# A change to a kernel

A Trainium2 kernel in Tile. Each change is traced through the code before it is run; then its result is given, and at the end why.

## The inputs

From the reference program:

~~~python
D_MODEL = 1024
BATCH = 1
SEQ = 512
DEPTH = 2
N_MIXERS = 3
GLA_HEADS = 4
GLA_DK = D_MODEL // 2 // GLA_HEADS
GLA_DV = D_MODEL // GLA_HEADS
GLA_RANK = 16
GLA_NORMALIZER = 16.0
GLA_CHUNK = 64
GLA_IN = 2 * GLA_HEADS * GLA_DK + 2 * GLA_HEADS * GLA_DV + GLA_RANK
GDN_HEADS = 8
GDN_DK = D_MODEL // GDN_HEADS
GDN_DV = D_MODEL // GDN_HEADS
GDN_CONV = 4
GDN_CHUNK = 64
GDN_CONV_CH = 2 * GDN_HEADS * GDN_DK + GDN_HEADS * GDN_DV
GDN_IN = GDN_CONV_CH + GDN_HEADS * GDN_DV + 2 * GDN_HEADS
SG_WIDTH = D_MODEL
SG_GROUPS = 8
SG_CHUNK = 128
D_FF = ((8 * D_MODEL // 3 + 127) // 128) * 128
FFN_CONV = 3
LN_EPS = 1e-5
RMS_EPS = 1e-6
ALPHA = (2 * DEPTH) ** 0.25
BETA = (8 * DEPTH) ** -0.25
N_GLA_LAYERS = len(range(0, DEPTH, N_MIXERS))
N_GDN_LAYERS = len(range(1, DEPTH, N_MIXERS))
N_SGU_LAYERS = len(range(2, DEPTH, N_MIXERS))
kernel_name = "hybrid_gla_gdn_sgu_convffn_deepnorm"
~~~

The reference program's inputs, by name, type and shape:

~~~text
x: float32 [1, 512, 1024]
gla_w_in: float32 [1, 1024, 3088]
gla_w_gk2: float32 [1, 16, 512]
gla_b_gk: float32 [1, 512]
gla_norm_w: float32 [1, 256]
gla_w_out: float32 [1, 1024, 1024]
gdn_w_in: float32 [1, 1024, 4112]
gdn_conv_w: float32 [1, 4, 3072]
gdn_a_log: float32 [1, 8]
gdn_dt_bias: float32 [1, 8]
gdn_norm_w: float32 [1, 128]
gdn_w_out: float32 [1, 1024, 1024]
sg_w_in: float32 [0, 1024, 2048]
sg_ln_g: float32 [0, 1024]
sg_ln_b: float32 [0, 1024]
sg_w_sp: float32 [0, 8, 128, 128]
sg_b_sp: float32 [0, 8, 128]
sg_w_out: float32 [0, 1024, 1024]
ffn_w_in: float32 [2, 1024, 5632]
ffn_conv_w: float32 [2, 3, 5632]
ffn_w_out: float32 [2, 2816, 1024]
ln_g: float32 [2, 2, 1024]
ln_b: float32 [2, 2, 1024]
~~~

## The kernel

This version passes the check below. Parts that the changes do not touch are left out, as marked.

~~~python
from contextlib import ExitStack
import concourse.bass as bass
import concourse.tile as tile
from concourse import mybir
from concourse.masks import make_identity
from concourse._compat import with_exitstack
F32 = mybir.dt.float32
F32R = mybir.dt.float32r
I32 = mybir.dt.int32
U8 = mybir.dt.uint8
AF = mybir.ActivationFunctionType
ALU = mybir.AluOpType
P = 128
D = 1024
S = 512
# ... lines 16 to 37 left out
LN_EPS = 1e-5
# ... lines 39 to 69 left out
class Trunk:
    def __init__(self, ctx, tc):
# ... lines 72 to 82 left out
        self.sp = ec(tc.tile_pool(name="small", bufs=4))
# ... lines 84 to 88 left out
        self.ident = self.keep([P, P], "ident")
        ones = self.keep([P, 32], "one")
        self.one, self.warm, self.eps = (ones[:, i:i + 1] for i in range(3))
        nc.gpsimd.memset(ones, 1.0)
        make_identity(nc, self.ident)
        nc.gpsimd.memset(self.eps, LN_EPS)
# ... lines 95 to 114 left out
        self.after = ()
# ... lines 116 to 139 left out
    def small(self, shape, s, dt=F32, bufs=None):
        return self.sp.tile(shape, dt, name=self.uid(s), tag=s, bufs=bufs)
    def own(self, shape, s, dt=F32):
        return self.mp.tile(shape, dt, name=self.uid(s), tag=s, bufs=1)
    def keep(self, shape, s, dt=F32):
        return self.cp.tile(shape, dt, name=self.uid(s), tag=s)
# ... lines 146 to 173 left out
    def mm(self, out, a, b, start=True, stop=True, joined=False):
# ... lines 175 to 179 left out
        if self.pin:
            self.tc.keep_in_program_order(t)
# ... lines 182 to 191 left out
    def tr(self, out, a, n=P):
        self.clk += 0.11
        t = self.nc.tensor.transpose(out, a, self.ident[:n, :n])
        if self.pin:
            self.tc.keep_in_program_order(t)
        return t
    def tr4(self, out, a, after=None):
# ... lines 199 to 225 left out
        for name, quarter, _, _ in FOLD:
# ... lines 227 to 230 left out
        for name, _, _ in GATED:
# ... lines 232 to 236 left out
    def issue(self, item):
# ... lines 238 to 248 left out
        if item[0] == "fm":
# ... lines 250 to 255 left out
            else:
# ... lines 257 to 263 left out
                if self.issued:
                    for load in self.late:
                        load()
        else:
            _, w, row, n, col, _ = item
            used = n * S
            self.load = nc.sync.dma_start(
# ... lines 271 to 324 left out
    def fold_load(self, group, quarter, i):
# ... lines 326 to 330 left out
        load = self.nc.sync.dma_start(t[:, :n * S].rearrange("p (j f) -> p j f", j=n),
                                      self.fold_rows(group, quarter, i))
        if group["f0"] == 0:
            self.behind(load, self.gb_load)
        group[quarter, i] = t
    def fold_sum(self, group, name, i):
# ... lines 337 to 341 left out
        if src:
            self.nc.gpsimd.dma_start(out, group[src, i][:, cols], accum_op=ALU.add)
        else:
            self.nc.gpsimd.dma_start(out.rearrange("p (j f) -> p j f", f=S), self.fold_rows(group, "b21", i),
                                     accum_op=ALU.add)
# ... lines 347 to 374 left out
    def issue_gated(self, group, name, i):
# ... lines 376 to 389 left out
        if added:
            nc.gpsimd.dma_start(t.rearrange("p (j f) -> p j f", j=2), self.gated_rows(group, added, i),
                                accum_op=ALU.add)
# ... lines 393 to 452 left out
                        self.mm(banks[i][:, :256], ws[i][half][part][:, blk(c)],
                                (self.xh, self.xl)[low][:, 4 * half + c, :256],
                                half + n + c == 0, half == 1 and n == 2 and c == 3)
                    if half == 0 and n == 0:
                        self.arrive(i)
                self.pump()
    def fm_items(self, items):
        start = 0 if all(self.is_set(("x", tb)) for tb in range(NTB)) else HALVES[self.spilled]
        first = items[:start]
        ws, banks = [], []
        for turn, half in enumerate((0, 1) if first else ()):
            self.wait(("x", 2 * half), ("x", 2 * half + 1))
            early = 2 if self.pin and not turn else 0
            for i, f in enumerate(first):
                if not turn:
                    ws.append(self.weight())
                    banks.append(self.psum("fm"))
                if i >= early:
                    self.fm_mms(banks[i], ws[i], half * 256, half * 256 + 256)
                elif i == early - 1:
                    self.open_items(banks, ws)
                if turn:
                    self.spend()
                    f(banks[i])
        for f in items[start:]:
            w = self.weight()
            ps = self.psum("fm")
            self.fm_mms(ps, w, 0, S)
            self.spend()
            f(ps)
    def tm_terms(self, ps, ah, al, wh, wl, first, last, joined=False):
        self.mm(ps, ah, wh, first, False, joined)
        self.mm(ps, ah, wl, False, False, joined)
        self.mm(ps, al, wh, False, last, joined)
    def tm_half(self, a, n, tail, done, slots=False, pieces=1):
        npair = (n + 1) // 2
        ps = [[self.psum("tm") for _ in range(pieces if tb == NTB - 1 else 1)] for tb in range(NTB)]
        def terms(tb, cp, w, piece=None):
            for i in range(len(ps[tb])) if piece is None else (piece,):
                cols = blk(i, S // len(ps[tb]))
                for j in range(min(2, n - 2 * cp)):
                    c = 2 * cp + j
                    self.tm_terms(ps[tb][i][:, cols], *a(c, tb), *(t[:, cols] for t in w[j]), c == 0, c == n - 1)
            self.pump()
        for cp in range(npair - tail):
            w = self.weight()
            for tb in range(NTB):
                terms(tb, cp, w)
            self.spend()
        ws = [self.weight() for _ in range(tail)]
        for tb in range(NTB):
            m = len(ps[tb])
            for piece in range(m):
                for i in range(tail):
                    terms(tb, npair - tail + i, ws[i], piece)
                    if tb == NTB - 1 and not slots:
                        self.spend()
                if m == 1:
                    done(tb, ps[tb][0])
                else:
                    done(tb, ps[tb][piece], piece, blk(piece, S // m))
    def out_proj(self, a, n, first, final, pieces=1):
        nc = self.nc
        self.st = [None] * NTB
        for hf in range(2):
            def done(tb, ps, piece=None, cols=slice(0, S), hf=hf):
                h, ps = self.h[tb][hf][:, cols], ps[:, cols]
                if first:
                    self.wait(("h", tb, hf))
                    nc.vector.scalar_tensor_tensor(h, h, ALPHA, ps, ALU.mult, ALU.add)
                else:
                    nc.vector.tensor_add(h, h, ps)
                self.vec(0.7, self.clk + 0.4)
                if final is not None:
                    if hf == 0:
                        self.st[tb] = self.small([P, 1 + (pieces if tb == NTB - 1 else 1), 6], f"ln_st{pieces}")
                    nc.vector.bn_stats(self.st[tb][:, hf + (piece or 0), :], h)
                    self.vec(0.7)
                    if hf == 1 and piece in (None, pieces - 1):
                        self.spawn(final(tb))
                        self.pump()
            last = hf == 1 and final is not None
            if last:
                self.sqrt_table()
                self.look = TAIL + WB
            self.tm_half(a, n, TAIL if last else 1, done, last, pieces if last else 1)
        self.look = LOOKAHEAD
    def out_rows(self, a, n, final, pieces):
        nc = self.nc
        self.sqrt_table()
        npair = (n + 1) // 2
        ws = []
        self.st = [None] * NTB
        for tb in range(NTB):
            for hf in range(2):
                if 2 * tb + hf > 2:
                    self.after = self.slotted[0], stats
                    self.look = min(WB, 2 * tb + hf - 2)
                    self.prefetch()
                    self.after = ()
                m = pieces if tb == NTB - 1 and hf else 1
                ps = [self.psum("tm") for _ in range(m)]
                while len(ws) < npair * (hf + 1):
                    self.look = 2 * npair - len(ws) - 1
                    ws.append(self.weight())
                w = [t for item in ws[npair * hf:npair * (hf + 1)] for t in item]
                if hf == 0:
                    self.st[tb] = self.small([P, 1 + (pieces if tb == NTB - 1 else 1), 6], f"ln_st{pieces}")
                for i in range(m):
                    cols = blk(i, S // m)
                    for c in range(n):
                        self.tm_terms(ps[i][:, cols], *a(c, tb), *(t[:, cols] for t in w[c]), c == 0, c == n - 1)
                        if c % 2:
                            self.pump()
                    h = self.h[tb][hf][:, cols]
                    nc.vector.tensor_add(h, h, ps[i][:, cols])
                    stats = nc.vector.bn_stats(self.st[tb][:, hf + i, :], h)
                    self.vec(1.4, self.clk + 0.4)
                    if hf and m > 1 and not i:
                        self.weighted(tb, cols)
            if m > 1:
                self.centred(cols.start)
            self.spawn(final(tb))
            self.pump()
        self.look = LOOKAHEAD
    def weighted(self, tb, cols):
        nc, gb = self.nc, self.ln_gb()
        t = self.slot("diag")
        self.minus, self.diag = t[:, :P], t[:, P:2 * P]
        nc.scalar.mul(self.minus, self.ident, -1.0)
        self.early = []
        for hf, part in ((0, slice(0, S)), (1, cols)):
            h = self.h[tb][hf][:, part]
            nc.vector.tensor_mul(h, h, gb[hf][:, part])
            self.early.append((h, gb[hf][:, part]))
    def centred(self, n):
        last = self.traced
        self.sums = []
        for h, _ in self.early:
            ps = self.psum("mid")[:, :h.shape[1]]
            self.behind(self.mm(ps, self.ident, h, True, False), last)
            self.sums.append(ps)
    def exp_ln_table(self):
        load = self.nc.scalar.preload_act_table_set("natural_log_exp_and_others")
        self.tc.keep_in_program_order(load)
        self.table(load)
    def behind(self, ins, other):
        self.tc.add_manual_dep(
            ins.ins, other.ins.name,
            mybir.DependencyInfo(mybir.DependencyClass.NoSync, mybir.DependencyReason.DATA), reason="order")
    def table(self, ins):
        if self.tabled is not None:
            self.behind(ins, self.tabled)
        self.tabled = ins
    def split_out(self, dst_h, dst_l, src):
        return self.nc.scalar.copy(dst_h, src), self.nc.vector.tensor_sub(dst_l, src, dst_h)
    def opening(self, *parts):
        if self.first is not None:
            for ins, other in zip(parts, self.first):
                self.behind(ins, other)
        self.first = parts
    def rsqrt(self, y, x, n):
        nc = self.nc
        t = self.small([P, n], f"rs_t{n}", bufs=2)
        yi = y.bitcast(I32)
        nc.vector.tensor_single_scalar(yi, x.bitcast(I32), 1, op=ALU.logical_shift_right)
        nc.vector.tensor_scalar(yi, yi, -1.0, float(0x5F3759DF), op0=ALU.mult, op1=ALU.add)
        nc.vector.tensor_scalar_mul(x, x, -0.5)
        for _ in range(3):
            nc.vector.tensor_mul(t, y, x)
            nc.vector.tensor_mul(t, t, y)
            nc.vector.scalar_tensor_tensor(y, t, 1.5, y, ALU.add, ALU.mult)
    def columns(self, specs):
        tiles, loads = [], []
        for rows, n, dst in sorted(specs, key=lambda t: -t[1]):
            at = next((i for i, used in enumerate(tiles) if used + n <= P), None)
            if at is None:
                at = len(tiles)
                tiles.append(0)
            loads.append((rows, n, dst, at, tiles[at]))
            tiles[at] += n
        t = self.slot("rows")
        for rows, n, dst, i, r in loads:
            self.nc.gpsimd.dma_start(t[r:r + n, blk(i)], rows)
        def turn():
            ps = self.psum("cols")
            for i, n in enumerate(tiles):
                self.tr(ps[:, i * P:i * P + n], t[:n, blk(i)], n)
            for _, n, dst, i, r in loads:
                self.nc.vector.tensor_copy(dst, ps[:, i * P + r:i * P + r + n])
        return turn
    def columns_late(self):
        self.turn_columns = self.columns(self.specs)
        yield 0.0
    def x_part(self, tb, hf):
        ps = self.psum("xT")
        self.tr4(ps, self.h[tb][hf])
        xs = (slice(None), slice(4 * hf, 4 * hf + 4), blk(tb))
        parts = self.split_out(self.xh[xs], self.xl[xs], c4(ps))
        if hf:
            self.set(("x", tb))
        return parts
    def load_x(self, x):
        nc = self.nc
        self.h = [[self.resid("h") for _ in range(2)] for _ in range(NTB)]
        def load(tb, hf):
            nc.sync.dma_start(self.h[tb][hf], x[blk(tb), blk(hf, S)])
            self.set(("h", tb, hf))
        for tb in range(2):
            load(tb, 0)
        self.arriving = load
        self.look = 2
        self.prefetch()
        self.look = 0
        self.tc.keep_in_program_order(nc.scalar.copy(self.warm, self.one))
        ps = self.psum("warm")
        ones = self.one.to_broadcast([P, S])
        for n in (S, S, 64):
            self.tc.keep_in_program_order(
                nc.tensor.matmul(ps[:, :n], ones[:, :P], ones[:, :n], start=True, stop=True))
        split = lambda i: self.pieces[i]()
        piece = split(0)
        first = self.x_part(0, 0)
        second = self.x_part(1, 0)
        self.behind(first[0], piece[0])
        self.behind(second[0], first[0])
        self.behind(second[1], first[1])
        self.behind(piece[1], second[1])
        self.first = (second[0], piece[1])
        self.opening(*split(2))
        def arrive(i):
            self.opening(*self.x_part(i, 1))
            self.opening(*split(2 * i + 1))
            if i:
                self.look = 1
                self.prefetch()
                for tb in range(2, NTB):
                    for hf in range(2):
                        load(tb, hf)
                self.look = LOOKAHEAD
                self.prefetch()
        self.arrive = arrive
        for tb in range(2):
            self.set(("x", tb))
        def second():
            for tb in range(2, NTB):
                for hf in range(2):
                    self.last = self.x_part(tb, hf)
                yield 1.2
        self.spawn(second(), 7.0)
    def ln_consts(self, g, b):
        self.lg, self.lb = self.keep([P, 4 * NC], "lg"), self.keep([P, 4 * NC], "lb")
        self.keep([P, 24], "pad")
        self.specs = [(w.rearrange("i j (c p) -> (i j c) p", p=P), 4 * NC, t)
                      for w, t in ((g, self.lg), (b, self.lb))]
    def ln_begin(self, li, g, b):
        self.li = li
        self.gb = None
        self.gb_rows = (g, b)
        for tb in range(NTB):
            self.flags.pop(("x", tb), None)
    def ln_gb(self, room=None):
        if self.gb is None:
            self.gb = []
            for src in self.gb_rows:
                for hf in range(2):
                    t = room.pop(0) if room else self.slot("gb")
                    self.gb_load = self.nc.sync.dma_start(t, src[blk(hf, S)].partition_broadcast(P))
                    self.gb.append(t)
        return self.gb
    def sqrt_table(self):
        load = self.nc.scalar.preload_act_table_set("sqrt_and_others")
        self.tc.keep_in_program_order(load)
        self.table(load)
    def ln_stats(self, tb, center=None):
        nc = self.nc
        mv = self.small([P, 2], "ln_mv")
        nc.vector.bn_aggr(mv, self.st[tb])
        root = self.small([P, 1], "ln_root")
        self.table(nc.scalar.activation(root, mv[:, 1:2], AF.Sqrt, bias=self.eps))
        hv = self.small([P, 1], "ln_var")
        nc.vector.tensor_scalar(hv, mv[:, 1:2], LN_EPS, -0.5, op0=ALU.add, op1=ALU.mult)
        if center is not None:
            center(mv)
        rs, t = self.small([P, 1], "ln_rs"), self.small([P, 1], "ln_t")
        nc.vector.reciprocal(rs, root)
        nc.vector.scalar_tensor_tensor(t, rs, hv, rs, ALU.mult, ALU.mult)
        nc.vector.scalar_tensor_tensor(rs, t, 1.5, rs, ALU.add, ALU.mult)
        self.vec(1.4)
        return mv, rs
    def ln(self, tb, spill=False):
        nc = self.nc
        li, h = self.li, self.h[tb]
        for hf in range(2):
            self.flags.pop(("h", tb, hf))
        mv, rs = self.ln_stats(tb)
        nb = self.small([P, 1], "ln_nb")
        nc.vector.scalar_tensor_tensor(nb, mv[:, 0:1], -1.0, rs, ALU.mult, ALU.mult)
        nc.scalar.activation(h[1], h[1], AF.Identity, bias=nb, scale=rs)
        nc.vector.tensor_scalar(h[0], h[0], mv[:, 0:1], rs, op0=ALU.subtract, op1=ALU.mult)
        ready = self.vec(0.65)
        yield ready - self.clk + 0.2
        for hf in range(2):
            ps = self.psum("xT")
            self.tr4(ps, h[hf])
            xf = self.slot("xf")
            for j in range(4):
                c = li * NC + 4 * hf + j
                if spill and hf and tb == NTB - 1:
                    nc.vector.tensor_scalar(xf[:, blk(j)], ps[:, blk(j)], self.lg[:, c:c + 1], self.lb[:, c:c + 1],
                                            op0=ALU.mult, op1=ALU.add)
                else:
                    nc.scalar.activation(xf[:, blk(j)], ps[:, blk(j)], AF.Identity,
                                         bias=self.lb[:, c:c + 1], scale=self.lg[:, c:c + 1])
            xs = (slice(None), slice(4 * hf, 4 * hf + 4), blk(tb))
            if hf == 0:
                nc.vector.tensor_copy(self.xh[xs], c4(xf))
                self.vec(0.42, self.clk + 1.8)
            else:
                nc.scalar.copy(self.xh[xs], c4(xf))
            nc.vector.tensor_sub(self.xl[xs], c4(xf), self.xh[xs])
            ready = self.vec(0.7, self.clk + (2.6 if hf else 0.0))
        self.set(("x", tb), max(0.1, ready - self.clk))
        yield 0.0
        self.spilled = spill
        if spill:
            for hf in range(2):
                nc.gpsimd.dma_start(self.hd[blk(tb), blk(hf, S)], h[hf])
            self.h[tb] = None
            return
        for i in range(NTB):
            yield from self.until(("x", i))
        yield RESID_DELAY + 10.0 * tb
        gb = self.ln_gb()
        for hf in range(2):
            nc.gpsimd.tensor_mul(h[hf], h[hf], gb[hf])
            nc.gpsimd.tensor_add(h[hf], h[hf], gb[2 + hf])
            self.set(("h", tb, hf))
            yield 5.0
    def ln_out(self, tb, out):
        nc = self.nc
        gb, h = self.ln_gb(), self.h[tb]
        last = tb == NTB - 1
        rest = slice(S // 2, S)
        def center(mv):
            if last:
                t = h[1][:, rest]
                nc.vector.scalar_tensor_tensor(t, t, mv[:, 0:1], gb[1][:, rest], ALU.subtract, ALU.mult)
                nc.scalar.mul(self.diag, self.minus, mv[:, 0:1])
                for ps, (_, g) in zip(self.sums, self.early):
                    self.mm(ps, self.diag, g, False, True)
                return
            for hf in range(2):
                nc.vector.scalar_tensor_tensor(h[hf], h[hf], mv[:, 0:1], gb[hf], ALU.subtract, ALU.mult)
        mv, rs = self.ln_stats(tb, center)
        if last:
            for src, hf, cols, queue in ((h[1][:, rest], 1, rest, nc.scalar), (self.sums[0], 0, slice(0, S), nc.sync),
                                         (self.sums[1], 1, slice(0, S // 2), nc.scalar)):
                t = h[hf][:, cols]
                nc.vector.scalar_tensor_tensor(t, src, rs, gb[2 + hf][:, cols], ALU.mult, ALU.add)
                queue.dma_start(out[blk(tb), hf * S + cols.start:hf * S + cols.stop], t)
            return
        for hf in range(2):
            m = 2 if tb == 1 and hf else 1
            for i in range(m):
                cols = blk(i, S // m)
                nc.vector.scalar_tensor_tensor(h[hf][:, cols], h[hf][:, cols], rs, gb[2 + hf][:, cols],
                                               ALU.mult, ALU.add)
                (nc.sync, nc.scalar)[i].dma_start(out[blk(tb), hf * S + cols.start:hf * S + cols.stop],
# ... lines 822 to 854 left out
    def ffn_consts(self, conv_w):
        cw = self.keep([P, 6 * NF], "ffn_cw" + str(len(self.specs)))
# ... lines 857 to 860 left out
    def ffn_conv(self, ps, cw, b, a):
# ... lines 862 to 864 left out
        for d in (1, 2):
            nc.vector.scalar_tensor_tensor(a[:, d:], ps[:, :S - d], tap(2 - d), a[:, d:], ALU.mult, ALU.add)
# ... lines 867 to 927 left out
    def folded(self, forms, first):
# ... lines 929 to 933 left out
        def update(name, r, ps):
            low, high = (r, 0), (r, 1)
            top, right = (2 + r, 0), (2 + r, 1)
            at, op = {"b11": (top, ALU.add), "t1": (high, ALU.add), "t2": (right, ALU.subtract), "b21": (top, ALU.add),
                      "t3": (high, ALU.subtract), "b22": (right, ALU.add), "t4": (low, ALU.add)}[name]
            tb, hf = at
            h = self.h[tb][hf]
            if at in fresh:
                fresh.remove(at)
                self.wait(("h", tb, hf))
                nc.vector.scalar_tensor_tensor(h, h, ALPHA, ps, ALU.mult, op)
# ... lines 945 to 948 left out
        for name, _, form, at in FOLD:
# ... lines 950 to 966 left out
    def split_y(self, y, hf, sg, nw, blocks=range(NTB), after=None, behind=None):
        nc = self.nc
        for tb in blocks:
# ... lines 970 to 974 left out
            for i in range(n):
                yh, yl, src = (view(a, i) for a in (*t, ps))
                nc.scalar.mul(yh, src, nw[:, i:i + 1])
                low = nc.vector.scalar_tensor_tensor(yl, src, nw[:, i:i + 1], yh, ALU.mult, ALU.subtract)
# ... lines 979 to 981 left out
    def x_forms(self, forms):
# ... lines 983 to 1022 left out
        both(b, c, ALU.add, c)
# ... lines 1024 to 1030 left out
    def x_forms_within(self, forms, part, pair, full, both):
# ... lines 1032 to 1055 left out
        both(b, d, ALU.add, d)
# ... lines 1057 to 1147 left out
    def gla_consts(self, w_gk2, b_gk, norm_w):
# ... lines 1149 to 1171 left out
        def small():
            yield 6.0
            turn()
        self.spawn(small(), 12.0)
    def gla(self, li, g, b):
# ... lines 1177 to 1181 left out
        for _ in range(GH):
# ... lines 1183 to 1200 left out
        def prepare(hd):
# ... lines 1202 to 1205 left out
            nc.scalar.activation(z, ps, AF.Identity, bias=self.b_gk[:, hd:hd + 1])
            nc.vector.scalar_tensor_tensor(na, z, -1.0, z, ALU.mult, ALU.min)
            nc.scalar.activation(na, na, AF.Exp)
            nc.scalar.activation(na, na, AF.Ln, bias=self.one)
# ... lines 1210 to 1212 left out
            nc.vector.tensor_tensor_scan(bc, self.reset, z, 0.0, ALU.mult, ALU.add)
# ... lines 1214 to 1233 left out
            dec = self.small([P, 4], "dec")
# ... lines 1235 to 1288 left out
        def core(hd):
# ... lines 1290 to 1305 left out
            for ck in range(3):
                if ck == 0:
                    nc.vector.tensor_copy(half(st, ck), half(pd, ck))
                else:
                    nc.vector.scalar_tensor_tensor(half(st, ck), half(st, ck - 1), dec[:, ck:ck + 1], half(pd, ck),
                                                   ALU.mult, ALU.add)
# ... lines 1312 to 1324 left out
            x = self.small([P, 4], "gla_x")
            nc.vector.tensor_scalar(x, ss[:, hd, :], 1.0 / 256.0, RMS_EPS, op0=ALU.mult, op1=ALU.add)
            self.rsqrt(rr[:, hd, :], x, 4)
            self.set(("core", hd), 1.0)
        def finish(hf, half):
            blocks = range(2 * half, 2 * half + 2)
            for tb in blocks:
                yield from self.until(("sg", tb, hf))
            for hd in (2 * hf, 2 * hf + 1):
                yield from self.until(("core", hd))
            for tb in blocks:
                t = sg[tb][hf]
                for hd in (2 * hf, 2 * hf + 1):
                    w = blk(hd % 2, 256)
                    last = nc.vector.scalar_tensor_tensor(t[:, w], o[hd][tb // 2][:, blk(tb % 2, 256)],
                                                          rr[:, hd, tb:tb + 1], t[:, w], ALU.mult, ALU.mult)
                    if half and not hf:
                        self.behind(last, self.third)
            yield 1.6
            self.split_y(y, hf, sg, self.gla_nw, blocks, last, None if hf or half else self.third)
        for hd in (0, 2):
            self.spawn(scores(hd))
        for hd in range(GH):
            self.spawn(core(hd))
        def v_done(tb, hf, t, src):
            if src is not t:
                nc.scalar.copy(t, src)
            v[tb][hf] = t
            self.set(("v", tb, hf), 1.2)
        def gate_done(tb, hf, t, src):
            nc.scalar.activation(t, src, AF.Silu)
            sg[tb][hf] = t
            self.set(("sg", tb, hf), 1.2)
        self.gated(forms, "v", v_done, False)
        for hf in range(2):
            for half in range(2):
                self.spawn(finish(hf, half))
        self.gated(forms, "sg", gate_done, True)
        self.mixer_out(y, li, g, b)
    def mixer_out(self, y, li, g, b, final=None):
        self.ln_begin(li, g, b)
        def a(c, tb):
            hf = c // 4
            self.wait(("y", tb, hf))
            return tuple(t[:, blk(c % 4)] for t in y[tb][hf])
        self.out_proj(a, NC, True, self.ln)
    def gdn_plan(self, w_in, w_out):
        for hd in range(DH):
            if hd == HEADSTART:
                self.plan_pad([(w_in, 4096, 8, 0), (w_in, 4104, 8, H0)])
            self.plan_fm(w_in, 1024 + hd * P)
        for base in (2048, 0):
            for hd in range(DH):
                self.plan_fm(w_in, base + hd * P)
        self.plan_gated(w_in, 3072, True)
        self.plan_out(w_out, 0, NC, TAIL)
    def gdn_consts(self, conv_w, a_log, dt_bias, norm_w):
        nc = self.nc
        self.gdn_cw = self.keep([P, 96], "gdn_cw")
        self.specs.append((conv_w.rearrange("k (b p) -> (k b) p", p=P), 96, self.gdn_cw))
        self.gdn_nw = self.keep([P, P], "gdn_nw")[:, :1]
        self.specs.append((norm_w.unsqueeze(0), 1, self.gdn_nw))
        self.gdn_al = self.keep([P, 2], "gdn_al")
        nc.gpsimd.dma_start(self.gdn_al[H0:H0 + 8, 0:1], a_log.unsqueeze(1))
        nc.gpsimd.dma_start(self.gdn_al[H0:H0 + 8, 1:2], dt_bias.unsqueeze(1))
    def lower(self, t, fill):
        return self.nc.gpsimd.affine_select(c4(t), c4(t), pattern=[[0, 4], [1, P]], compare_op=ALU.is_ge,
                                            fill=fill, base=0, channel_multiplier=-1)
    def gdn_conv(self, ps, b, a):
        nc = self.nc
        tap = lambda k: self.gdn_cw[:, k * 24 + b:k * 24 + b + 1]
        nc.scalar.activation(a, ps, AF.Identity, scale=tap(3))
        for d in (1, 2, 3):
            self.conv = nc.vector.scalar_tensor_tensor(a[:, d:], ps[:, :S - d], tap(3 - d), a[:, d:],
                                                       ALU.mult, ALU.add)
        self.table(nc.scalar.activation(a, a, AF.Silu))
        return a
    def gdn(self, li, g, b):
        nc = self.nc
        self.flags = {f: t for f, t in self.flags.items() if f[0] in ("x", "h")}
        self.stage("gdn", SLOTS)
        self.resets()
        hs = slice(H0, H0 + 8)
        al = self.gdn_al
        spilled = self.gb_rows
        keep = lambda s: self.own([P, DH, 4], s)
        eb, neb, ebl, cd = (keep(s) for s in ("gd_eb", "gd_neb", "gd_ebl", "gd_cd"))
        bn, bp, rk, nb = keep("gd_bn"), keep("gd_bp"), keep("gd_rk"), keep("gd_nb")
        ssq, rr = self.own([P, 2, DH, 4], "gd_ssq"), self.own([P, DH, 4], "gd_rr")
        bt = self.own([P, 4, 64], "gd_bt")
        q, k, v, am, rm, pj = ([None] * DH for _ in range(6))
        ba = self.slot("ba")
        nc.gpsimd.memset(ba[:64, :], 0.0)
        def ba_done(ps):
            self.exp_ln_table()
            z, na = self.slot("z"), self.slot("na")
            nc.scalar.copy(z[:64, :], ps[64:, :])
            nc.vector.tensor_add(z[:64, :], z[:64, :], ps[:64, :])
            self.table(nc.scalar.activation(ba[:8, :], z[:8, :], AF.Exp, scale=-1.0))
            nc.scalar.activation(z[hs, :], z[hs, :], AF.Identity, bias=al[hs, 1:2])
            nc.vector.scalar_tensor_tensor(na[hs, :], z[hs, :], -1.0, z[hs, :], ALU.mult, ALU.min)
            self.table(nc.scalar.activation(na[hs, :], na[hs, :], AF.Exp))
            self.table(nc.scalar.activation(na[hs, :], na[hs, :], AF.Ln, bias=self.one[hs, :]))
            nc.vector.scalar_tensor_tensor(z[hs, :], z[hs, :], 0.0, na[hs, :], ALU.max, ALU.add)
            ea = self.own([P, 1], "gd_ea")
            self.tc.keep_in_program_order(nc.scalar.activation(ea[hs, :], al[hs, 0:1], AF.Exp))
            nc.vector.tensor_scalar(z[hs, :], z[hs, :], ea[hs, :], -1.0, op0=ALU.mult, op1=ALU.mult)
            nc.vector.tensor_tensor_scan(ba[hs, :], self.reset[hs, :], z[hs, :], 0.0, ALU.mult, ALU.add)
            nc.gpsimd.dma_start(self.drow, ba[hs, :])
            self.spawn(decays(), 14.0)
        def decays():
            for hd in range(DH):
                pj[hd] = dt = self.slot("dt")
                nc.gpsimd.dma_start(dt, self.drow[hd].partition_broadcast(P))
            ps = self.psum("bat")
            for ck in range(4):
                self.tr(ps[:, blk(ck, 64)], ba[:64, blk(ck)], 64)
            nc.vector.tensor_copy(bt, ps[:, :256].rearrange("p (c i) -> p c i", c=4))
            nc.vector.tensor_scalar_add(bt[:, :, :8], bt[:, :, :8], 1.0)
            bh = bt[:, :, H0:H0 + 8].rearrange("p c h -> p h c")
            nc.vector.tensor_scalar_mul(nb, bh, -1.0)
            yield 1.0
            yield DECAYS_DELAY
            for h0 in range(0, DH, 4):
                for hd in range(h0, h0 + 4):
                    self.behind(self.lower(pj[hd], NEVER), self.conv)
                yield 2.4
                for hd in range(h0, h0 + 4):
                    dt = pj[hd]
                    for ck in range(4):
                        e = nc.scalar.activation(dt[:, blk(ck)], dt[:, blk(ck)], AF.Exp, bias=nb[:, hd, ck:ck + 1])
                        self.table(e)
                        self.behind(e, self.conv)
                    nc.scalar.copy(ebl[:, hd, :], c4(dt)[:, :, 127])
                    self.set(("dt", hd), 1.2 * (hd - h0) + 2.0)
                yield 6.0
            self.table(nc.scalar.activation(eb, bh, AF.Exp))
            nc.vector.tensor_scalar_mul(neb, eb, -1.0)
            nc.vector.tensor_mul(cd, eb, ebl)
            self.set("decays", 1.0)
        def squares(hd):
            for i in (hd, hd + 1):
                pt = self.psum("qT")
                self.tr4(pt, q[i])
                for ck in range(4):
                    nc.scalar.activation(pt[:, blk(ck)], pt[:, blk(ck)], AF.Square, accum_out=ssq[:, 0, i, ck:ck + 1])
                self.set(("ssq", 0, i))
        def k_done(ps, hd):
            k[hd] = self.gdn_conv(ps, 8 + hd, self.resid("conv"))
            if hd % 2:
                self.spawn(k_task(hd - 1), K_DELAY)
        def q_done(ps, hd):
            q[hd] = self.gdn_conv(ps, hd, self.slot("conv"))
            if hd % 2:
                self.spawn(q_task(hd - 1), CONV_DELAY)
        def k_task(hd):
            dg = []
            for i in (hd, hd + 1):
                pg = self.psum("pg")
                self.mm4(pg, k[i], k[i])
                am[i] = a = self.slot("am")
                nc.scalar.copy(a, pg)
                t = self.slot("dg")
                nc.gpsimd.affine_select(c4(t), c4(a), pattern=[[0, 4], [1, P]], compare_op=ALU.is_equal,
                                        fill=0.0, base=0, channel_multiplier=-1)
                dg.append(t)
            yield 2.0
            for i in (hd, hd + 1):
                nc.vector.tensor_reduce(ssq[:, 1, i, :], c4(dg[i - hd]), axis=mybir.AxisListType.X, op=ALU.add)
# ... lines 1494 to 1498 left out
            nc.vector.scalar_tensor_tensor(bp[:, h2, :], ssq[:, 1, h2, :], RMS_EPS,
                                           bt[:, :, h2].rearrange("p c h -> p h c"), ALU.add, ALU.mult)
            nc.vector.reciprocal(bp[:, h2, :], bp[:, h2, :])
            nc.vector.tensor_scalar_mul(bn[:, h2, :], bp[:, h2, :], -1.0)
            for i in (hd, hd + 1):
                a = am[i]
                for ck in range(4):
                    nc.vector.scalar_tensor_tensor(a[:, blk(ck)], a[:, blk(ck)], bn[:, i, ck:ck + 1],
                                                   pj[i][:, blk(ck)], ALU.mult, ALU.mult)
# ... lines 1508 to 1528 left out
        def base():
# ... lines 1530 to 1535 left out
            for j in range(31):
                n, m = 31 - j, j + 1
                tv = tmp[:, :n * m].rearrange("p (i c) -> p i c", i=n)
                nc.vector.tensor_tensor(tv, m3[:, j, j + 1:].unsqueeze(2).to_broadcast([P, n, m]),
                                        t3[:, j, :m].unsqueeze(1).to_broadcast([P, n, m]), ALU.mult)
# ... lines 1541 to 1640 left out
        def norms(which, to):
# ... lines 1642 to 1644 left out
            x = self.small([P, 32], "gd_x")
# ... lines 1646 to 1648 left out
            if which:
                nc.vector.scalar_tensor_tensor(y, x, -2.0, y, ALU.mult, ALU.mult)
# ... lines 1651 to 1666 left out
        ss, r2 = keep("gd_ss"), keep("gd_r2")
        sg = [[None, None] for _ in range(NTB)]
        y = [[None, None] for _ in range(NTB)]
        def chain(g):
# ... lines 1671 to 1677 left out
            for ck in range(4):
                sl, one = blk(ck), slice(ck, ck + 1)
                vv = yy = v[g][ck]
                if ck > 0:
# ... lines 1682 to 1685 left out
                    for w, hd in heads:
                        nc.vector.scalar_tensor_tensor(yy[:, w], ps[:, w], neb[:, hd, one], vv[:, w],
                                                       ALU.mult, ALU.add)
# ... lines 1689 to 1709 left out
                if ck < 3:
# ... lines 1711 to 1715 left out
                    else:
                        for w, hd in heads:
                            nc.vector.scalar_tensor_tensor(s[:, w], s[:, w], cd[:, hd, one], ps[:, w],
                                                           ALU.mult, ALU.add)
# ... lines 1720 to 1733 left out
            x = self.small([P, 16], "gd_x2")
            rs = self.small([P, 16], "gd_rs2")
# ... lines 1736 to 1738 left out
            nc.vector.tensor_scalar(x, x, GDN_SCALE * GDN_SCALE / P, RMS_EPS, op0=ALU.mult, op1=ALU.add)
            self.rsqrt(rs, x, 16)
            nc.vector.scalar_tensor_tensor(r2[:, hs4, :], rs.rearrange("p (h c) -> p h c", h=4), GDN_SCALE,
                                           rr[:, hs4, :], ALU.mult, ALU.mult)
            self.set(("r2", g), 2.5)
        def finish(hf, half):
# ... lines 1745 to 1750 left out
            for tb in blocks:
                t = sg[tb][hf]
                for hd in range(4 * hf, 4 * hf + 4):
                    w = blk(hd % 4)
                    last = nc.vector.scalar_tensor_tensor(t[:, w], v[hf][tb][:, w], r2[:, hd, tb:tb + 1], t[:, w],
                                                          ALU.mult, ALU.mult)
# ... lines 1757 to 1849 left out
~~~

## The check

Each version is built for the chip and then run in the instruction-level simulator with its race detector on. The run must end, and the outputs must be finite and agree with the reference within bounds. A version can fail by a data race, a semaphore race, a deadlock, NaN or inf, wrong values, a read of memory that it has not written, or a refusal by the build. The simulator fills memory that was never written with NaN and refuses most reads of bytes that still belong to an earlier tile. Tile gives a tile its slot at its first write; tiles of one tag take their slots in the order in which the code first writes them, while other ready work may be reordered; a deadlock over slots is found when the kernel is built.

## Change 1, to the kernel above

~~~diff
--- before.py
+++ after.py
@@ -533,13 +533,11 @@
                         self.pump()
             last = hf == 1 and final is not None
             if last:
-                self.sqrt_table()
                 self.look = TAIL + WB
             self.tm_half(a, n, TAIL if last else 1, done, last, pieces if last else 1)
         self.look = LOOKAHEAD
     def out_rows(self, a, n, final, pieces):
         nc = self.nc
-        self.sqrt_table()
         npair = (n + 1) // 2
         ws = []
         self.st = [None] * NTB
@@ -618,10 +616,9 @@
         nc.vector.tensor_single_scalar(yi, x.bitcast(I32), 1, op=ALU.logical_shift_right)
         nc.vector.tensor_scalar(yi, yi, -1.0, float(0x5F3759DF), op0=ALU.mult, op1=ALU.add)
         nc.vector.tensor_scalar_mul(x, x, -0.5)
-        for _ in range(3):
-            nc.vector.tensor_mul(t, y, x)
-            nc.vector.tensor_mul(t, t, y)
-            nc.vector.scalar_tensor_tensor(y, t, 1.5, y, ALU.add, ALU.mult)
+        nc.vector.tensor_mul(t, y, x)
+        nc.vector.tensor_mul(t, t, y)
+        nc.vector.scalar_tensor_tensor(y, t, 1.5, y, ALU.add, ALU.mult)
     def columns(self, specs):
         tiles, loads = [], []
         for rows, n, dst in sorted(specs, key=lambda t: -t[1]):
@@ -720,22 +717,16 @@
                     self.gb_load = self.nc.sync.dma_start(t, src[blk(hf, S)].partition_broadcast(P))
                     self.gb.append(t)
         return self.gb
-    def sqrt_table(self):
-        load = self.nc.scalar.preload_act_table_set("sqrt_and_others")
-        self.tc.keep_in_program_order(load)
-        self.table(load)
     def ln_stats(self, tb, center=None):
         nc = self.nc
         mv = self.small([P, 2], "ln_mv")
         nc.vector.bn_aggr(mv, self.st[tb])
-        root = self.small([P, 1], "ln_root")
-        self.table(nc.scalar.activation(root, mv[:, 1:2], AF.Sqrt, bias=self.eps))
+        rs, t = self.small([P, 1], "ln_rs"), self.small([P, 1], "ln_t")
+        nc.vector.tensor_scalar(rs, mv[:, 1:2], LN_EPS, 1.0, op0=ALU.add, op1=ALU.mult)
         hv = self.small([P, 1], "ln_var")
         nc.vector.tensor_scalar(hv, mv[:, 1:2], LN_EPS, -0.5, op0=ALU.add, op1=ALU.mult)
         if center is not None:
             center(mv)
-        rs, t = self.small([P, 1], "ln_rs"), self.small([P, 1], "ln_t")
-        nc.vector.reciprocal(rs, root)
         nc.vector.scalar_tensor_tensor(t, rs, hv, rs, ALU.mult, ALU.mult)
         nc.vector.scalar_tensor_tensor(rs, t, 1.5, rs, ALU.add, ALU.mult)
         self.vec(1.4)
~~~

### Trace

1. The hunks in order. Hunk 1 drops `self.sqrt_table()` from `out_proj` under `if last:` and from the head of `out_rows`; it touches the ScalarE table order only. Hunk 2 turns `for _ in range(3):` in `rsqrt` into a single pass over `y`, `x`, `t` (tag `rs_t{n}`, two slots). Hunk 3 removes the method `sqrt_table`, and in `ln_stats` removes the tile `ln_root` and its `AF.Sqrt` activation; it allocates `rs` and `t` earlier, writes `rs` with a `tensor_scalar`, and removes `nc.vector.reciprocal(rs, root)`.

2. Does a caller of `sqrt_table` survive? The printed calls are those in `out_proj` and `out_rows`, and both go. The unprinted ranges might hold another, which cannot be seen. The name `self.eps` loses its printed reader; its memset stays and does no harm.

3. Table ordering. `sqrt_table` made a preload, kept it in program order and passed it to `self.table(load)`. `table` only chains NoSync edges: `if self.tabled is not None: self.behind(ins, self.tabled)`. Without the load, the next caller hangs from the earlier `self.tabled`, an earlier instruction of the same engine. That edge points backward in program order, so no cycle is formed. No semaphore is waited on by hand here. The remaining ScalarE functions in the LN path are Identity, copy and mul; the Trainium skill's page "ScalarE: Activation LUTs" says such cheap functions appear in every set and that a pass puts a load before an activation that needs one. So this removal closes without a value change.

4. `rsqrt` by hand. The caller in `gla` core gives `x` = mean square + RMS_EPS, shape [P, 4]; `y` is `rr[:, hd, :]`. The first two instructions form y0 from `0x5F3759DF` minus the shifted bits. The constant as fp32 and the fp32 arithmetic round integers near 1.6e9 to multiples of 64 to 128, a relative change near 1e-5, which is small beside the seed error. The seed's relative error is at most about 3.4e-2.

5. Then `x` becomes -0.5x, `t` = y·x, `t` = t·y = -0.5·x·y², and y = (t + 1.5)·y. One Newton step maps error e to about 1.5·e². With e = 0.034 this gives 1.7e-3 at worst; a second step gives about 4.6e-6, a third is at fp32 rounding. So after the change the inverse RMS factors `rr` in GLA and `rs` in GDN carry up to 1.75e-3 of relative error, always low in magnitude. Would that alone break a bound? The bounds are not printed. The kernel splits operands into high and low parts (`xh`, `xl`, three matmuls in `tm_terms`), which suggests a tight one, yet the size cannot be settled from this step.

6. `ln_stats` now, line by line. `mv` gets mean and variance from `bn_aggr`. Before: `root` = sqrt(var + eps), `hv` = (var + eps)·(-0.5), `rs` = 1/root, `t` = (rs·hv)·rs = -0.5·(var+eps)·rs², then rs = (t + 1.5)·rs. That was a Newton refinement of a good estimate 1/sqrt(v), v = var + eps.

7. After: `nc.vector.tensor_scalar(rs, mv[:, 1:2], LN_EPS, 1.0, op0=ALU.add, op1=ALU.mult)` sets rs = (var + eps)·1.0 = v. No reciprocal, no shift trick, no pow follows. So the seed is v itself. Then `t` = (v·(-0.5v))·v = -0.5·v³, and rs = (1.5 - 0.5·v³)·v.

8. Is v so near one that the seed might serve? The needed value is v^(-1/2). Let v = 1 + d: the correct value is about 1 - 0.5d, the seed is 1 + d, and the step gives (1 + d)(1.5 - 0.5(1 + 3d)) = (1 + d)(1 - 1.5d), about 1 - 0.5d. First order agrees, so only v very close to one would pass. For v = 2 the result is 2·(1.5 - 4) = -5 against 0.707. For v = 1.5 it is 1.5·(1.5 - 1.6875) = -0.28 against 0.816. For v = 0.5 it is 0.5·(1.5 - 0.0625) = 0.72 against 1.414.

9. What is v in this kernel? In `out_proj` the residual is `scalar_tensor_tensor(h, h, ALPHA, ps, ALU.mult, ALU.add)` with ALPHA = (2·2)^0.25 = 1.414. For an input h of unit variance the variance is 2 plus the branch's, so v is at least near 2 for rows that follow a LN with gain about one. In the first layer h is the raw x; whether it is unit normal is in `setup_inputs`, which is not printed. In later LNs h is the LN output times g plus b, so with g near one v is again about 2, and `folded` also uses ALPHA. The result is therefore wrong by a factor of several, with its sign flipped.

10. Does LN's scale-invariance hide it? `rs` multiplies the centred row: `tensor_scalar(h[0], h[0], mv[:, 0:1], rs, ...)`. Nothing afterwards normalises a row before it is added to a branch, and in `ln_out` it feeds the output directly: `scalar_tensor_tensor(t, src, rs, gb[2 + hf][:, cols], ...)`. The last LN has `rs` proportional to a wrong scale, and the output lands as about -5 times the correct direction or worse. Not hidden.

11. Could it blow up to inf instead? A wrong row of about (-5)·1.41 = -7 in standard deviation, times ALPHA = -10, gives v about 100 in the second LN; then rs = 100·(1.5 - 5e5), about -5e7, so h about 5e8. Next v = 2·(2.5e17) = 5e17, v³ = 1.2e53 exceeds fp32's 3.4e38, so `t` becomes inf: a third LN gives -inf for rs and inf, possibly NaN, in h. How many LNs are there? DEPTH = 2 with a mixer and a FFN each; `ln_begin(self, li, ...)` indexes by layer and sublayer, and `ln_consts` rearranges `(i j)` into 4·NC columns, so four LNs in all.

12. Correction to step 11's precision: follow more carefully, with branch contributions. LN0: v0 about 2 plus the branch; if x has unit variance, v0 = 2.1 gives rs = 2.1·(1.5 - 4.63) = -6.6; h std = 6.6·1.45 = 9.6. LN1: v = 2·92 = 184 plus a FFN part which can grow with the input; rs = 184·(1.5 - 3.1e6), -5.7e8; h std about 7.8e9. Before LN2: the residual alone gives v about 1.2e20; `rs*hv` = -7e39 already overflows fp32. So `t` is -inf, `rs` = -inf, h = centred·(-inf) gives ±inf, and centring zeros give NaN. That holds whenever v0 lies well away from one.

13. Do intermediate stages overflow sooner? The FFN's products on x of size 10 stay finite; on 1e10 in GDN conv and mm4 of k with k gives 1e22 or so, finite, and the `AF.Square` sums of q likewise; the other GDN stages are not followed here. The latest point is LN2. If instead x were small, say v0 = 0.01, rs = 0.015, h std 0.0015, v near 1e-5, then values stay finite but wrong.

14. Operands and slots: `rs`, `t` are [P, 1] tags of `small` with four slots each; `ln_t` is now written as before, after `center`. `rs` is written before `center` runs, and of the statistics tiles `center` reads `mv` only. In `ln_stats` `rs` and `hv` are written and read on VectorE, and Tile orders the conflicting accesses to each. Legal, and every byte is written before it is read.

15. Weighing. The fault certain on every schedule is the missing inverse square root seed in `ln_stats`; the single step in `rsqrt` is a lesser error on the way. With unit-scale inputs, four LNs in cascade and ALPHA = 1.414, the third LN is expected to overflow fp32, so inf or NaN should be met before any comparison with the reference; plain wrong values remain the alternative if the drawn scale is small. Forecast: non-finite values.

Verdict before the run: it produces NaN or inf (chance of passing: 2 in 100).

### Result

The version produced NaN or inf.

~~~text
NonfiniteError: ln_t_742_4549 has 120 nonfinite elements, 93.75%
~~~

## Trying a fix

Steps 7 and 12: `ln_t_742_4549` is `t` of `ln_stats`, 120 of 128 values overflowed because `rs` is seeded with v itself. `rsqrt` must supply the seed, leaving -0.5·v in `hv`. Step 5's 1.7e-3 error gets a second pass, still fewer than three.

~~~diff
--- before.py
+++ after.py
@@ -617,7 +617,8 @@
         nc.vector.tensor_scalar(yi, yi, -1.0, float(0x5F3759DF), op0=ALU.mult, op1=ALU.add)
         nc.vector.tensor_scalar_mul(x, x, -0.5)
-        nc.vector.tensor_mul(t, y, x)
-        nc.vector.tensor_mul(t, t, y)
-        nc.vector.scalar_tensor_tensor(y, t, 1.5, y, ALU.add, ALU.mult)
+        for _ in range(2):
+            nc.vector.tensor_mul(t, y, x)
+            nc.vector.tensor_mul(t, t, y)
+            nc.vector.scalar_tensor_tensor(y, t, 1.5, y, ALU.add, ALU.mult)
     def columns(self, specs):
         tiles, loads = [], []
@@ -723,7 +724,7 @@
         nc.vector.bn_aggr(mv, self.st[tb])
         rs, t = self.small([P, 1], "ln_rs"), self.small([P, 1], "ln_t")
-        nc.vector.tensor_scalar(rs, mv[:, 1:2], LN_EPS, 1.0, op0=ALU.add, op1=ALU.mult)
         hv = self.small([P, 1], "ln_var")
-        nc.vector.tensor_scalar(hv, mv[:, 1:2], LN_EPS, -0.5, op0=ALU.add, op1=ALU.mult)
+        nc.vector.tensor_scalar(hv, mv[:, 1:2], LN_EPS, 1.0, op0=ALU.add, op1=ALU.mult)
+        self.rsqrt(rs, hv, 1)
         if center is not None:
             center(mv)
~~~

The shifted-bits seed lies within 3.4e-2 for any positive variance, and two passes plus the kept step in `ln_stats` bring it to fp32 rounding. The GLA and GDN norms stay near 5e-6. The new tag `rs_t1` adds two tiny slots where four of `ln_root` went. Remaining risks are an unprinted bound tighter than that and an order that the longer VectorE chain changes; both look small. Chance of passing: 87 in 100.

The patched version passed the check.

The run confirms that a true inverse-root seed for `ln_stats` removes the non-finite values; the patched version was not run on a chip. The patch cures the fault and keeps the sqrt table out, but gives up one of the two `rsqrt` passes that the change had saved. That second pass is not proven necessary, since no run had the new seed with a single pass. An extra step inside `ln_stats` alone, from the seed v, would not have cured it: at v = 2 the first step gives -5 and the next 117.5, further from 0.707.

## Why change 1 failed

The rule comes from the code: the Newton step `(t + 1.5)·rs` needs a seed near v^(-1/2), for it refines an estimate and does not make one. Before the change the `AF.Sqrt` activation into `root` and `nc.vector.reciprocal(rs, root)` supplied that seed.

On a chip (not run) the same fp32 arithmetic, which the Trainium skill's VectorE page gives for that engine, would yield the same bad results.

The trace in hindsight. Step 7, the seed being v itself, decided it; steps 11 and 12 carried it to overflow.

Step 12 is false in "That holds whenever v0 lies well away from one": v0 = 0.5 gives rs = 0.72 and h std 0.51, and from there, the branch apart, no overflow within the four LayerNorms. Step 10's "about -5 times the correct direction" is, at v = 2, -5/0.707, about -7.1 times. Step 9's "v is again about 2" for the later LayerNorms is false for the changed kernel, since it takes the earlier LayerNorm to normalise; steps 11 and 12 follow the grown variance instead.

The input scale in steps 9 to 12 was a guess, `setup_inputs` not being printed; the result settles that the variance grew enough. The third LayerNorm as the place stays unconfirmed. One pass in `rsqrt` was not run alone, and the patched version has two; whether one fails by itself is open.

To carry over. When a change replaces the seed of a Newton step for an inverse square root, evaluate the seed and one step at a realistic argument such as v = 2, then follow the result through the following normalisations.
